# A change to a kernel

A Trainium2 kernel in Tile. Each change is traced through the code before it is run; then its result is given, and at the end why.

## The inputs

From the reference program:

~~~python
D_MODEL = 1024
BATCH = 1
SEQ = 512
DEPTH = 1
DEC_BATCH = 1
DEC_SEQ = 32
PAST_LEN = 128
CHUNK = 64
N_META = 16
D_MIX = D_MODEL
RET_HEADS = 4
RET_DK = 128
RET_DV = 128
MLA_HEADS = 4
MLA_NOPE = 128
MLA_ROPE = 64
MLA_V = 128
MLA_Q_LORA = 256
MLA_KV_LORA = 128
D_FF = 2816
ROPE_BASE = 10000.0
LN_EPS = 1e-5
RMS_EPS = 1e-6
Q_BLOCK = 128
DN_ALPHA = (2 * DEPTH) ** 0.25
DN_BETA = (8 * DEPTH) ** -0.25
OFF_KR = RET_HEADS * RET_DK
OFF_VR = 2 * RET_HEADS * RET_DK
OFF_GR = OFF_VR + RET_HEADS * RET_DV
OFF_CQ = OFF_GR + RET_HEADS * RET_DV
OFF_CKV = OFF_CQ + MLA_Q_LORA
OFF_KPE = OFF_CKV + MLA_KV_LORA
D_IN = OFF_KPE + MLA_ROPE
kernel_name = "hymba_retnet_mla_macaron_deepnorm_stream_step"
_drawn_inputs = setup_inputs
def setup_inputs(seed: int = 0) -> dict:
    key = jax.random.key(seed)
    ks = jax.random.split(key, 23)
    nrm = lambda k, shape, s=1.0: jax.random.normal(k, shape, jnp.float32) * s
    gain = lambda k, n: 1.0 + 0.02 * jax.random.normal(k, (n,), jnp.float32)
    return {
        "x_prompt": nrm(ks[0], (BATCH, SEQ, D_MODEL)),
        "x_sample": nrm(ks[1], (DEC_BATCH, DEC_SEQ, D_MODEL)),
        "cache_mla_ckv": nrm(ks[2], (DEC_BATCH, PAST_LEN, MLA_KV_LORA)),
        "cache_mla_kpe": nrm(ks[3], (DEC_BATCH, PAST_LEN, MLA_ROPE)),
        "state_ret": nrm(ks[4], (DEC_BATCH, RET_HEADS, RET_DK, RET_DV), 0.3),
        "meta_tokens": nrm(ks[5], (N_META, D_MODEL)),
        "ffn1_w_in": nrm(ks[6], (D_MODEL, 2 * D_FF), D_MODEL ** -0.5),
        "ffn1_w_out": nrm(ks[7], (D_FF, D_MODEL), DN_BETA * D_FF ** -0.5),
        "ln1_g": gain(ks[8], D_MODEL),
        "ln1_b": nrm(ks[9], (D_MODEL,), 0.02),
        "w_mix_in": nrm(ks[10], (D_MODEL, D_IN), D_MODEL ** -0.5),
        "ret_gn_g": gain(ks[11], RET_HEADS * RET_DV),
        "mla_q_norm_g": gain(ks[12], MLA_Q_LORA),
        "mla_w_uq": nrm(ks[13], (MLA_Q_LORA, MLA_HEADS * (MLA_NOPE + MLA_ROPE)), MLA_Q_LORA ** -0.5),
        "mla_kv_norm_g": gain(ks[14], MLA_KV_LORA),
        "mla_w_ukv": nrm(ks[15], (MLA_KV_LORA, MLA_HEADS * (MLA_NOPE + MLA_V)), MLA_KV_LORA ** -0.5),
        "w_mix_out": nrm(ks[16], (D_MIX, D_MODEL), DN_BETA * D_MIX ** -0.5),
        "ln2_g": gain(ks[17], D_MODEL),
        "ln2_b": nrm(ks[18], (D_MODEL,), 0.02),
        "ffn2_w_in": nrm(ks[19], (D_MODEL, 2 * D_FF), D_MODEL ** -0.5),
        "ffn2_w_out": nrm(ks[20], (D_FF, D_MODEL), DN_BETA * D_FF ** -0.5),
        "ln3_g": gain(ks[21], D_MODEL),
        "ln3_b": nrm(ks[22], (D_MODEL,), 0.02),
    }
def setup_inputs(seed=0):
    import zlib
    import numpy as np
    out = dict(_drawn_inputs(seed))
    spreads = {}
    factors = {'cache_mla_kpe': 2.852,
     'ret_gn_g': 8.0,
     'mla_q_norm_g': 8.0,
     'mla_kv_norm_g': 2.854,
     'ln2_g': 2.844,
     'ln2_b': 2.862,
     'ln3_g': 2.747,
     'ln3_b': 2.828}
    for name, (base, spread) in spreads.items():
        noise = np.random.default_rng([zlib.crc32(name.encode()), seed]).standard_normal(out[name].shape)
        drawn = base * np.exp(spread * noise) if base else spread * noise
        out[name] = __import__('jax').numpy.asarray(drawn.astype(out[name].dtype))
    for name, factor in factors.items():
        out[name] = (out[name] * factor).astype(out[name].dtype)
    return out
~~~

## The kernel

This version passes the check below. Parts that the changes do not touch are left out, as marked.

~~~python
import math
from contextlib import ExitStack
import numpy as np
import concourse.bass as bass
import concourse.tile as tile
from concourse import mybir
from concourse._compat import with_exitstack
F32 = mybir.dt.float32
F32R = mybir.dt.float32r
I32 = mybir.dt.int32
AF = mybir.ActivationFunctionType
ALU = mybir.AluOpType
AX = mybir.AxisListType
PSUM = bass.MemoryType.PSUM
P = 128
D = 1024
DFF = 2816
NM = 16
SEQ = 512
DEC = 32
PAST = 128
T = NM + SEQ + DEC
TQ = SEQ + DEC
KD = D // P
KF = DFF // P
NH = 4
ALPHA = 2.0 ** 0.25
LN_EPS = 1e-5
RMS_EPS = 1e-6
SC = 192.0 ** -0.5
DKS = 128.0 ** -0.5
NEG = -3.0e38
# ... lines 33 to 48 stand in the diff
class Weave:
    def __init__(self):
        self.t = 0.0
        self.tasks = []
    def spawn(self, prio, gen, after=0.0):
        self.tasks.append([prio, self.t + after, gen])
    def run(self):
        while self.tasks:
            best, soon = None, None
            for k in self.tasks:
                r = k[1]() if callable(k[1]) else k[1]
                if r is None:
# ... lines 61 to 76 left out
def trunk(ctx, tc, xa, xb, w1f, w1, w1o, wmix, wuq, wukv, wmo, w2, w2o, lnp, gng, qg, kvg,
          ckvc, kpec, st0, tabs, dmask, kdec, ident_d,
          o_y, o_ckv, o_kpe, o_ps, o_ss):
    nc = tc.nc
    lg = _gamma()
# ... lines 82 to 88 stand in the diff
    cnt = [0]
    def nm(s):
        cnt[0] += 1
# ... lines 92 to 97 stand in the diff
        return tmp.tile([P, NA], F32, tag="half", name=nm(s))[:, :n]
    def bank(s="ps"):
# ... lines 100 to 143 stand in the diff
    nc.vector.memset(table, 0.0)
    nc.scalar.copy(table[:, 0:1], table[:, 1:2])
# ... lines 146 to 167 stand in the diff
    ones = {}
    for n in (1024, 256, 128):
        ones[n] = cst.tile([P, P], F32, name=f"ones{n}")
# ... lines 171 to 175 left out
    lnt = cst.tile([P, 6, KD], F32, name="lnt")
    nc.sync.dma_start(lnt, lnp)
    for i in range(0, 6, 2):
        nc.vector.tensor_scalar(lnt[:, i], lnt[:, i], RS, None, ALU.mult)
# ... lines 180 to 187 left out
    def rsqrt(v, y, a, w):
# ... lines 189 to 194 left out
        nc.vector.scalar_tensor_tensor(a, a, -10.0 / 3.0, a, ALU.add, ALU.mult)
        nc.vector.scalar_tensor_tensor(y, a, 5.0, w, ALU.add, ALU.mult)
        return y
    def rsqrt_small(v, p, n):
        t = [sm.tile([P, 10], F32, tag=tag, name=nm(tag))[:p, :n] for tag in ("rs_y", "rs_a", "rs_w")]
        return rsqrt(v, *t)
    def diag(dg, r, p, n, scale=RS):
        return nc.vector.scalar_tensor_tensor(
            dg[:p, :n * p].rearrange("a (n b) -> a n b", n=n),
            ident[:p, :p].unsqueeze(1).broadcast_to([p, n, p]),
            scale,
            r.unsqueeze(2).broadcast_to([p, n, p]),
# ... lines 207 to 239 stand in the diff
            elif m == 1:
                self.s = tmp.tile([P, NA], F32R, tag="half", name=nm("lns"))[:, :n]
                nc.vector.tensor_tensor(out=self.s, in0=self.hi(0), in1=self.hi(1), op=ALU.add)
                wv.spawn(1, self.centre(), 4000.0)
        def centre(self):
            n = self.n
            ps = bank("lnc")
            mm(ps[:, :n], avg, self.s, True, True)
# ... lines 248 to 268 stand in the diff
                wv.spawn(0, self.finish(), 1500.0)
        def finish(self):
            n = self.n
            mu = bank("lnmu")
            mb = half(n, "lnmb")
            if self.wide:
                mm(mu[:, :n], ones[1024], self.d, True, True)
                st = bank("lnms")
                mm(st[:, :n], ones[1024], self.q, True, True)
                m2, r, ra, rw = [t[:, i, :n] for t in [tp.tile([P, 2, NA], F32, tag="big", name=nm("lnt"))
                                                       for _ in range(2)] for i in range(2)]
                nc.scalar.activation(m2, mu[:, :n], AF.Square)
# ... lines 281 to 283 left out
            else:
# ... lines 285 to 296 left out
                last = diag(dg, rsqrt_small(v, pt, 4), pt, 4, 1.0)
# ... lines 298 to 308 left out
            for m in range(8):
                g, b = lnt[:, 2 * li, m:m + 1], lnt[:, 2 * li + 1, m:m + 1]
                if m < 3 and self.wide:
                    nc.vector.tensor_tensor(self.hi(m), self.hi(m), mb, ALU.subtract)
                (nc.gpsimd if self.sink and self.wide and m > 5 else nc.vector).tensor_tensor(out=self.hi(m), in0=self.hi(m), in1=r, op=ALU.mult)
                if self.sink:
                    if m % 2 == 0:
                        fo = tp.tile([P, 2, NA], F32, tag="big", name=nm("fo"))
                    if m % 3 == 2:
                        nc.vector.tensor_scalar(fo[:, m % 2, :n], self.hi(m), g, b, ALU.mult, ALU.add)
                    else:
                        nc.scalar.activation(fo[:, m % 2, :n], self.hi(m), AF.Identity, bias=b, scale=g)
# ... lines 321 to 393 stand in the diff
    mix = [[None] * 8, [None] * 8]
    done = {}
    def rope(dst, src_ps, cs, cos, sin, blk):
        n = cs.stop - cs.start
        t = half(n, "rope")
        for a in range(0, P, 2 * blk):
            lo_, hi_ = slice(a, a + blk), slice(a + blk, a + 2 * blk)
            nc.vector.tensor_tensor(t[lo_], src_ps[hi_], sin[hi_, cs], ALU.mult)
# ... lines 402 to 407 stand in the diff
        for i, (ps, c) in enumerate(pieces):
            nc.vector.tensor_reduce(mx[:, i:i + 1], ps, AX.X, ALU.max, negate=True)
        if two:
            nc.vector.tensor_tensor(mx[:, 0:1], mx[:, 0:1], mx[:, 1:2], ALU.min)
        su = sm.tile([P, 2], F32, tag="su", name=nm("su"))
        n = 0
        for i, (ps, c) in enumerate(pieces):
            w = ps.shape[1]
            nc.scalar.activation(pr[:, c:c + w], ps, AF.Exp, bias=mx[:, 0:1], accum_out=su[:, i:i + 1])
            n += w
        if two:
            nc.vector.tensor_tensor(su[:, 0:1], su[:, 0:1], su[:, 1:2], ALU.add)
        rc = sm.tile([P, 1], F32, tag="rc", name=nm("rc"))
# ... lines 421 to 428 stand in the diff
        ws = [load_w(wmix[0], KD)]
        units = [("gate", 0), ("gate", 1), ("qkv", 0), ("qkv", 1), ("qkv", 2), ("qkv", 3), ("gate", 2), ("gate", 3)]
        seq = []
        for name, h in units:
            seq += [(wmix, 4 + 4 * h + u) for u in (range(3) if name == "qkv" else [3])]
        seq += [(wmo, 0), (wmo, 1), (wmo, 2)]
        ahead = []
        def fetch(n):
# ... lines 437 to 443 stand in the diff
        dm_sb = big(4 * P, "dm")
        nc.sync.dma_start(dm_sb, dmask[0])
        qd_sb = big(4 * P, "qd")
        nc.sync.dma_start(qd_sb, dmask[1])
        cc = cst.tile([P, PAST], F32, name="cc")
        nc.sync.dma_start(cc, ckvc)
        kc_pe = cst.tile([P, PAST], F32, name="kc_pe")
        nc.sync.dma_start(kc_pe, kpec)
        s0 = big(NH * P, "s0")
        nc.sync.dma_start(s0, st0)
        for hf in range(2):
            yield lns[hf].ready
            n, cs = own[hf].stop, both[hf]
            ps = [bank() for _ in range(4)]
            for g in ([0], [1], [2], [3]) if hf == 0 else ([0, 1], [2, 3]):
                if len(ws) < 4:
                    ws.append(load_w(wmix[len(ws)], KD))
                for k in range(KD):
                    for u in g:
                        c = live[hf] if u > 1 else own[hf]
                        mm3(ps[u][:, :c.stop - c.start], ws[u], k, xs[hf][k], c, k == 0, k == KD - 1)
                    if k % 4 == 3:
                        yield 0
                if 0 in g:
                    nc.scalar.copy(ckv[:, cs], ps[0][:, :n])
                if 1 in g:
                    rope(kpe[:, cs], ps[1][:, :n], cs, cos2, sin2, 32)
                for u in g:
# ... lines 472 to 479 stand in the diff
            fetch(1 if len(seq) > 12 else 3 if len(seq) < 4 else 2)
            for hf in range(2):
                ps = bank()
                n = cols[hf].stop - cols[hf].start
                for k in range(KD):
                    mm3(ps[:, :n], w, k, xs[hf][k], cols[hf], k == 0, k == KD - 1)
                    if k % 2:
# ... lines 487 to 499 stand in the diff
            st = bank("rms")
            pt = T // 5
            for j in range(5):
                c = slice(j * pt, j * pt + pt)
                mm(st[:pt, j:j + 1], sq[0][:, c], ones[128][:, 0:1], True, True)
            for j in range(5):
                c = slice(j * pt, j * pt + pt)
                mm(st[:pt, 5 + j:6 + j], sq[1][:, c], ones[256][:, 0:1], True, True)
            v = sm.tile([P, 10], F32, tag="rms_v", name=nm("rmsv"))[:pt]
            nc.vector.tensor_scalar(v, st[:pt, 0:10], RMS_EPS, None, ALU.add)
            r = rsqrt_small(v, pt, 10)
            dgs = []
            for i in range(2):
                dg = big(s="dg")
                diag(dg, r[:, 5 * i:5 * i + 5], pt, 5, RS * (SC if i else 1.0))
                dgs.append(dg)
            yield 3500.0
            for i, dg in enumerate(dgs):
                for c0, n in ((0, 4 * pt), (4 * pt, pt)):
                    ps = bank("bc")
                    mm(ps[:, :n], one1[:pt, :], dg[:pt, c0:c0 + n], True, True)
                    cs = slice(c0, c0 + n)
                    if i == 0:
                        nc.vector.scalar_tensor_tensor(ckv[:, cs], ckv[:, cs], kvg_sb, ps[:, :n], ALU.mult, ALU.mult)
                    else:
# ... lines 525 to 531 stand in the diff
                    split(cq[hf][i], slice(0, HQ), cqr[i][:, NM + hf * HQ:NM + hf * HQ + HQ])
            yield 2000.0
            kn = [big(s="kn") for _ in range(NH)]
# ... lines 535 to 547 stand in the diff
            for m in range(6):
                for hf in range(2):
                    cq_c = slice(NM + hf * HQ, NM + hf * HQ + HQ)
                    ps = bank()
                    for k in range(2):
                        mm3(ps[:, :HQ], wq[k], m, cq[hf][k], slice(0, HQ), k == 0, k == 1)
                    if m < NH:
                        nc.scalar.copy(qn[m][:, hq[hf]], ps[:, :HQ])
                    else:
                        rope(qr[m - NH][:, hq[hf]], ps[:, :HQ], cq_c, cos2, sin2, 32)
                    yield 0
            vt = []
            for a in [ckv[:, 0:NM], ckv[:, sa], cc] + [ckv[:, NM + P * j:NM + P * j + P] for j in range(4)]:
# ... lines 561 to 567 stand in the diff
            vmeta, vnew, vcache, vfr = vt[0], vt[1], vt[2], vt[3:]
            for h in range(NH):
                for hf in range(2):
                    mix[hf][NH + h] = pair("mix")
            yield from sample(qn, qr, kn, kcn, vmeta, vnew, vcache)
            def lane(hs):
                for h in hs:
                    for i in range(4):
                        yield from block(h, i, qn, qr, kn, vmeta, vfr)
                    done["mla", h] = wv.t + 1500.0
            for j, hs in enumerate(LANES[1:]):
                wv.spawn(3, lane(hs), LAT_LANE)
            yield from lane(LANES[0])
        def sample(qn, qr, kn, kcn, vmeta, vnew, vcache):
            ps = bank("sc")
            for h in range(NH):
                a = slice(32 * h, 32 * h + 32)
                pb = slice(64 * (h % 2), 64 * (h % 2) + 64)
# ... lines 586 to 592 left out
            ns = NM + DEC + PAST
# ... lines 594 to 615 left out
        def block(h, i, qn, qr, kn, vmeta, vfr):
            pb = slice(64 * (h % 2), 64 * (h % 2) + 64)
# ... lines 618 to 656 left out
        def retain(h, q, k, vv, gs):
# ... lines 658 to 663 left out
            for c in range(4):
                cs = slice(NM + P * c, NM + P * c + P)
# ... lines 666 to 671 left out
            xp = bank("xp")
# ... lines 673 to 683 left out
            for c in range(4):
                cs = slice(NM + P * c, NM + P * c + P)
# ... lines 686 to 700 left out
            for c in range(4):
                cs = slice(c * P, c * P + P)
# ... lines 703 to 716 left out
            for c in range(4):
                cs = slice(c * P, c * P + P)
# ... lines 719 to 725 left out
            for c in range(5):
                src, p = (o[:, c * P:c * P + P], P) if c < 4 else (os_, DEC)
# ... lines 728 to 747 left out
            nc.vector.tensor_tensor(g[:, SEQ:TQ], g[:, SEQ:TQ], ex[:, 0:DEC], ALU.mult)
            for hf in range(2):
                mix[hf][h] = pair("mix")
                split(mix[hf][h], slice(0, HQ), g[:, hq[hf]])
            done["ret", h] = wv.t + 2500.0
            yield 0
        wv.spawn(2, latents())
        gs = [None] * NH
        def gate(h):
            gs[h] = g = big(TQ, "g")
            yield from unit(lambda hf, ps: nc.scalar.activation(g[:, hq[hf]], ps, AF.Silu), live)
# ... lines 759 to 768 stand in the diff
        return ahead
    def mix_out(lns, ahead):
        order = [("ret", 0), ("ret", 1), ("ret", 2), ("mla", 0), ("mla", 1), ("mla", 2), ("mla", 3), ("ret", 3)]
        ws = ahead + [load_w(wmo[m], KD) for m in range(len(ahead), 4)]
        for hf in range(2):
            for m0 in (0, 4):
                if m0 == 0 and hf == 0:
                    ps = [bank() for _ in range(4)]
# ... lines 777 to 783 stand in the diff
                    for u in range(2):
                        lns[hf].add(u, ps[u])
                    for u in range(2, 4):
                        lns[hf].add(u, ps[u])
                else:
                    for m in range(m0, m0 + 4):
                        ps = bank()
                        for k in range(8):
                            mm3(ps[:, :HQ], ws[m], k, mix[hf][k], slice(0, HQ), k == 0, k == 7)
# ... lines 793 to 813 stand in the diff
def _tables():
# ... lines 815 to 821 stand in the diff
    sin1 = np.concatenate([np.sin(a1), -np.sin(a1)], 0)
    cos2 = np.concatenate([np.cos(a2)] * 4, 0)
    sin2 = np.concatenate([np.sin(a2), -np.sin(a2)] * 2, 0)
    tabs = np.stack([cos1, sin1, cos2, sin2]).astype(np.float32)
    i = np.arange(P, dtype=np.float64)
    rel = i[None, :] - i[:, None]
    dm = np.zeros((2, P, NH, P))
    for h in range(NH):
        dm[0, :, h] = np.where(rel >= 0, np.exp(lg[h] * np.maximum(rel, 0)) * DKS, 0.0)
        dm[1, :, h] = np.exp(lg[h] * (i + 1.0))[None, :]
    kd = np.zeros((P, NH, 3))
# ... lines 833 to 838 stand in the diff
    return np.ascontiguousarray(
        w.reshape(k // P, P, m // P, P).transpose(2, 1, 0, 3)).reshape(m // P, P, k // P * P)
def _cols(v):
    return np.ascontiguousarray(v.reshape(-1, P).T)
_OUTS = [("o_y", (KD, P, TQ)), ("o_ckv", (P, T)), ("o_kpe", (64, T)), ("o_ps", (NH, P, P)), ("o_ss", (NH, P, P))]
def kernel(**inp):
# ... lines 845 to 857 stand in the diff
    for h in range(NH):
        for u in range(4):
            cols.append(wm[:, 512 * u + P * h:512 * u + P * h + P])
    wmix = _tiles(np.concatenate(cols, 1))
    uq = a["mla_w_uq"].reshape(2, P, NH, 192)
    wuq = np.ascontiguousarray(np.concatenate(
        [uq[..., :128].reshape(2, P, 512), uq[..., 128:].reshape(2, P, 256)], -1))
    ukv = a["mla_w_ukv"].reshape(P, NH, 2, P)
    wukv = np.ascontiguousarray(ukv.transpose(0, 2, 1, 3)).reshape(P, 2 * NH * P)
    lnp = np.ascontiguousarray(np.stack(
        [_cols(a[n]) for n in ("ln1_g", "ln1_b", "ln2_g", "ln2_b", "ln3_g", "ln3_b")], 1))
# ... lines 869 to 876 stand in the diff
        "ckvc": np.ascontiguousarray(a["cache_mla_ckv"][0].T),
        "kpec": np.ascontiguousarray(np.concatenate([kpt, kpt], 0)),
        "st0": np.ascontiguousarray(a["state_ret"][0].transpose(1, 0, 2)).reshape(P, NH * P),
# ... lines 880 to 882 left out
    args = [nc.dram_tensor(f"in_{n}", v.shape, F32, kind="ExternalInput").ap() for n, v in ins.items()]
    args += [nc.dram_tensor(n, s, F32, kind="ExternalOutput").ap() for n, s in _OUTS]
    with tile.TileContext(nc) as tc:
# ... lines 886 to 893 stand in the diff
~~~

## The check

Each version is built for the chip and then run in the instruction-level simulator with its race detector on. The run must end, and the outputs must be finite and agree with the reference within bounds. A version can fail by a data race, a semaphore race, a deadlock, NaN or inf, wrong values, a read of memory that it has not written, or a refusal by the build. The simulator fills memory that was never written with NaN and refuses most reads of bytes that still belong to an earlier tile. Tile gives a tile its slot at its first write; tiles of one tag take their slots in the order in which the code first writes them, while other ready work may be reordered; a deadlock over slots is found when the kernel is built.

## Change 1, to the kernel above

~~~diff
--- before.py
+++ after.py
@@ -33,16 +33,23 @@
 MAGIC = 1595932665.0
 RS0, RS1 = 0.703952253, 2.38924456
 RS = -0.375 * RS0
-NBIG = 63
+NBIG = 45
 NHALF = 12
+NPART = 26
+NRAW = 4
 NWARM = 9
 WIDE = (False, False, True, False)
 LANES = ((0, 2), (1, 3))
 LAT_LANE = 4000.0
 LAT_SM, LAT_PK, LAT_R0, LAT_R1, LAT_R2, LAT_R3, LAT_G, LAT_LN = 5000.0, 1500.0, 2500.0, 2500.0, 3000.0, 4500.0, 1500.0, 5500.0
 NA = 288
-NB = T - NA
+HB = T // 2
+HM = NM // 2
+TW = T + HM
 HQ = TQ // 2
+KQ = KD // 2
+NFIRST = 4
+GROUPS = (8, 8, 6)
 def _gamma():
     lg = np.log(1.0 - np.exp2(-5.0 - np.arange(NH, dtype=np.float32))).astype(np.float32)
     return lg.astype(np.float64)
@@ -82,7 +89,9 @@
     wv = Weave()
     cst = ctx.enter_context(tc.tile_pool(name="cst", bufs=1))
     tp = ctx.enter_context(tc.tile_pool(name="tp", bufs=NBIG))
-    wp = ctx.enter_context(tc.tile_pool(name="wp", bufs=4))
+    wp = ctx.enter_context(tc.tile_pool(name="wp", bufs=NRAW))
+    wk = ctx.enter_context(tc.tile_pool(name="wk", bufs=NPART))
+    xp_ = ctx.enter_context(tc.tile_pool(name="xp", bufs=2 * KD))
     tmp = ctx.enter_context(tc.tile_pool(name="tmp", bufs=NHALF))
     sm = ctx.enter_context(tc.tile_pool(name="sm", bufs=4))
     pp = ctx.enter_context(tc.tile_pool(name="pp", bufs=8, space=PSUM))
@@ -92,6 +101,8 @@
         return f"{s}_{cnt[0]}"
     def big(n=T, s="t"):
         return tp.tile([P, 2 * NA], F32, tag="big", name=nm(s))[:, :n]
+    def part(dt=F32, s="w"):
+        return wk.tile([P, 4 * P], dt, tag="part", name=nm(s))
     def pair(s="t"):
         return tp.tile([P, 2, NA], F32R, tag="big", name=nm(s))
     def half(n=NA, s="h"):
@@ -100,44 +111,42 @@
         return pp.tile([P, 512], F32, tag="ps", name=nm(s))
     def f32(ap):
         return ap.bitcast(F32)
-    def mm(out, lhsT, rhs, start, stop):
+    def mm(out, lhsT, rhs, start, stop, more=False):
         n = rhs.shape[-1]
-        nc.tensor.matmul(out, lhsT, rhs, start=start, stop=stop)
-        wv.t += max(25.0, n / 2.4 + 2.5) if rhs.dtype == F32R else max(58.0, n / 0.6 + 5.0)
+        nc.tensor.matmul(out, lhsT, rhs, start=start, stop=stop, skip_group_check=more)
+        wv.t += max(110.0, n / 2.4 + 11.7) if rhs.dtype == F32R else max(98.0, n / 0.6 + 8.0)
     def tr(out, in_, idt):
         nc.tensor.transpose(out, in_, idt)
         wv.t += max(58.0, idt.shape[-1] / 1.2)
-    def load_w(src, nb, wide=False):
-        raw = wp.tile([P, 8 * P], F32, tag="wr", name=nm("wr"), bufs=3)
+    def load_raw(src, nb):
+        raw = wp.tile([P, 8 * P], F32, tag="wr", name=nm("wr"))
         nc.sync.dma_start(raw[:, :nb * P], src)
-        if wide:
-            ts = [pair("ww") for _ in range((nb + 1) // 2)]
-            for i, t in enumerate(ts):
-                n = min(2, nb - 2 * i) * P
-                r = raw[:, 2 * i * P:2 * i * P + n]
-                nc.scalar.copy(t[:, 0, :n], r)
-                nc.vector.tensor_tensor(t[:, 1, :n], r, f32(t[:, 0, :n]), ALU.subtract)
-            def get(b):
-                c = slice(b % 2 * P, b % 2 * P + P)
-                return ts[b // 2][:, 0, c], ts[b // 2][:, 1, c]
-            return get
-        hi = wp.tile([P, 8 * P], F32R, tag="wh", name=nm("wh"))
-        lo = wp.tile([P, 8 * P], F32R, tag="wl", name=nm("wl"))
-        nc.scalar.copy(hi[:, :nb * P], raw[:, :nb * P])
-        for c in (slice(0, nb // 2 * P), slice(nb // 2 * P, nb * P)):
-            nc.vector.tensor_tensor(out=lo[:, c], in0=raw[:, c], in1=f32(hi[:, c]), op=ALU.subtract)
-        return lambda b: (hi[:, b * P:b * P + P], lo[:, b * P:b * P + P])
-    def mm3(ps, w, b, x, cs, start, stop):
+        return raw
+    def rounded(src, n=4 * P, early=False):
+        hi, lo = [tp.tile([P, 2 * NA], F32R, tag="big", name=nm(s)) if early else part(F32R, s) for s in ("wh", "wl")]
+        nc.scalar.copy(hi[:, :n], src)
+        nc.vector.tensor_tensor(out=lo[:, :n], in0=src, in1=f32(hi[:, :n]), op=ALU.subtract)
+        return hi, lo
+    def load_w(src, nb, early=False):
+        raw = load_raw(src, nb)
+        ts = []
+        for c in range(0, nb, 4):
+            n = min(4, nb - c) * P
+            ts.append(rounded(raw[:, c * P:c * P + n], n, early))
+        def get(b):
+            c = slice(b % 4 * P, b % 4 * P + P)
+            return ts[b // 4][0][:, c], ts[b // 4][1][:, c]
+        return get
+    def mm3(ps, w, b, x, cs, start, stop, more=False):
         wh, wl = w(b)
-        mm(ps, wh, x[:, 0, cs], start, False)
-        mm(ps, wh, x[:, 1, cs], False, False)
-        mm(ps, wl, x[:, 0, cs], False, stop)
+        mm(ps, wh, x[:, 0, cs], start, False, more)
+        mm(ps, wh, x[:, 1, cs], False, False, more)
+        mm(ps, wl, x[:, 0, cs], False, stop, more)
     def split(x, cs, src, eng=None):
         nc.scalar.copy(x[:, 0, cs], src)
         (eng or nc.vector).tensor_tensor(out=x[:, 1, cs], in0=src, in1=f32(x[:, 0, cs]), op=ALU.subtract)
+    xr = [[xp_.tile([P, NA], F32, tag="xr", name=nm("xr")) for _ in range(KD)] for _ in range(2)]
     xs = [[None] * KD, [None] * KD]
-    first_h = [wp.tile([P, 8 * P], F32R, tag="wh", name=nm("wh")) for _ in range(4)]
-    first_l = [wp.tile([P, 8 * P], F32R, tag="wl", name=nm("wl")) for _ in range(4)]
     warm = cst.tile([P, P], F32, name="warm")
     nc.vector.memset(warm, 0.0)
     table = cst.tile([P, 2], F32, name="table")
@@ -146,22 +155,18 @@
     wps = bank("warm")
     for _ in range(NWARM):
         nc.tensor.matmul(wps[:, :P], warm, warm, start=True, stop=True)
+    first = []
     for k in range(KD):
-        q, c = divmod(k, 2)
-        c = slice(c * 4 * P, (c + 1) * 4 * P)
         raw = big(4 * P, "w0")
         tc.keep_in_program_order(nc.sync.dma_start(raw, w1f[k]))
-        t = half(s="xin")
-        tc.keep_in_program_order(nc.sync.dma_start(t, xa[k]))
+        tc.keep_in_program_order(nc.sync.dma_start(xr[0][k][:, :HB], xa[k]))
         xs[0][k] = pair("x")
-        split(xs[0][k], slice(0, NA), t, nc.gpsimd if k % 2 else nc.vector)
-        nc.scalar.copy(first_h[q][:, c], raw)
-        nc.vector.tensor_tensor(first_l[q][:, c], raw, f32(first_h[q][:, c]), ALU.subtract)
+        split(xs[0][k], slice(0, HB), xr[0][k][:, :HB], nc.gpsimd if k % 2 else nc.vector)
+        first.append(rounded(raw, early=True))
     for k in range(KD):
-        t = half(s="xin")
-        last_in = tc.keep_in_program_order(nc.sync.dma_start(t[:, :NB], xb[k]))
+        last_in = tc.keep_in_program_order(nc.sync.dma_start(xr[1][k][:, :HB], xb[k]))
         xs[1][k] = pair("x")
-        split(xs[1][k], slice(0, NB), t[:, :NB], nc.gpsimd)
+        split(xs[1][k], slice(0, HB), xr[1][k][:, :HB], nc.gpsimd)
     ctx.enter_context(tc.issue_after(last_in.ins))
     ident = cst.tile([P, P], F32, name="ident")
     nc.sync.dma_start(ident, ident_d)
@@ -207,33 +212,27 @@
             ALU.mult, ALU.mult,
         )
     class LayerNorm:
-        def __init__(self, xt, cs, ln_i, eps, scale, wide, sink=None, quick=False):
-            self.xt, self.cs, self.n, self.ln_i, self.eps, self.scale = xt, cs, cs.stop - cs.start, ln_i, eps, scale
+        def __init__(self, x, xt, cs, ln_i, eps, scale, wide, sink=None, quick=False):
+            self.x, self.xt, self.cs, self.n, self.ln_i, self.eps, self.scale = x, xt, cs, cs.stop - cs.start, ln_i, eps, scale
             self.sink = sink
             self.wide = wide
             self.quick = quick
             self.done = None
-            self.y = [None] * KD
+            self.scaled = [False] * KD
+            self.sq = [None] * KD
             self.c = None
             self.added = 0
         def hi(self, m):
-            return self.y[m][:, 0, :self.n]
-        def lo(self, m):
-            return self.y[m][:, 1, :self.n]
-        def prep(self, m):
-            self.y[m] = tp.tile([P, 2, NA], F32, tag="big", name=nm("y"))
-            xh, xl = f32(self.xt[m][:, 0, self.cs]), f32(self.xt[m][:, 1, self.cs])
-            nc.vector.scalar_tensor_tensor(self.lo(m), xl, self.scale, self.c, ALU.mult, ALU.subtract)
-            nc.vector.scalar_tensor_tensor(self.hi(m), xh, self.scale, self.lo(m), ALU.mult, ALU.add)
+            return self.x[m][:, self.cs]
+        def part(self, m, ps):
+            if self.scaled[m]:
+                nc.vector.tensor_tensor(self.hi(m), self.hi(m), ps[:, :self.n], ALU.add)
+            else:
+                nc.vector.scalar_tensor_tensor(self.hi(m), self.hi(m), self.scale, ps[:, :self.n], ALU.mult, ALU.add)
+            self.scaled[m] = True
         def add(self, m, ps):
             n = self.n
-            if self.y[m] is None:
-                self.y[m] = tp.tile([P, 2, NA], F32, tag="big", name=nm("y"))
-                xh, xl = f32(self.xt[m][:, 0, self.cs]), f32(self.xt[m][:, 1, self.cs])
-                nc.vector.scalar_tensor_tensor(self.hi(m), xl, self.scale, ps[:, :n], ALU.mult, ALU.add)
-                nc.vector.scalar_tensor_tensor(self.hi(m), xh, self.scale, self.hi(m), ALU.mult, ALU.add)
-            else:
-                nc.vector.tensor_tensor(self.hi(m), self.hi(m), ps[:, :n], ALU.add)
+            self.part(m, ps)
             self.added += 1
             if self.c is not None:
                 self.moments(m)
@@ -248,21 +247,23 @@
             self.c = half(n, "lnc")
             nc.scalar.copy(self.c, ps[:, :n])
             for m in range(8):
-                if self.y[m] is None:
-                    self.prep(m)
+                if self.scaled[m]:
+                    nc.vector.tensor_tensor(self.hi(m), self.hi(m), self.c, ALU.subtract)
                 else:
-                    nc.vector.tensor_tensor(self.hi(m), self.hi(m), self.c, ALU.subtract)
+                    nc.vector.scalar_tensor_tensor(self.hi(m), self.hi(m), self.scale, self.c, ALU.mult, ALU.subtract)
+                    self.scaled[m] = True
             for m in range(self.added):
                 self.moments(m)
             yield 0
         def moments(self, m):
             n = self.n
-            nc.scalar.activation(self.lo(m), self.hi(m), AF.Square)
+            self.sq[m] = half(n, "lnsq")
+            nc.scalar.activation(self.sq[m], self.hi(m), AF.Square)
             if m == 1:
                 self.d, self.q = half(n, "lnd"), half(n, "lnq")
             if m:
                 first = m == 1
-                for i, (acc, part) in enumerate(((self.d, self.hi), (self.q, self.lo))):
+                for i, (acc, part) in enumerate(((self.d, self.hi), (self.q, lambda i: self.sq[i]))):
                     e = nc.vector if m == 7 or self.quick and i == 0 else nc.gpsimd
                     e.tensor_tensor(out=acc, in0=part(0) if first else acc, in1=part(m), op=ALU.add)
             if m == 7:
@@ -321,73 +322,160 @@
                     if m % 2:
                         self.sink(m, fo[:, :, :n])
                 else:
-                    nc.scalar.activation(self.lo(m), self.hi(m), AF.Identity, bias=b, scale=g)
+                    nc.scalar.activation(self.hi(m), self.hi(m), AF.Identity, bias=b, scale=g)
                     self.xt[m] = pair("x")
-                    split(self.xt[m], self.cs, self.lo(m), nc.gpsimd if m % 2 else nc.vector)
+                    split(self.xt[m], slice(0, n), self.hi(m), nc.gpsimd if m % 2 else nc.vector)
             self.done = wv.t + LAT_LN
             yield 0
         def ready(self):
             return self.done
-    def ffn(first, groups, wi, wo, cols, lns, ready=(None, None)):
-        ns = [c.stop - c.start for c in cols]
+    def quads(j, wi):
+        g, u = load_raw(wi(2 * j), KD), load_raw(wi(2 * j + 1), KD)
+        a11, a12, a21, a22 = g[:, :4 * P], g[:, 4 * P:], u[:, :4 * P], u[:, 4 * P:]
+        s1, s2, s4 = part(s="s1"), part(s="s2"), part(s="s4")
+        e = nc.gpsimd
+        e.tensor_tensor(out=s1, in0=a21, in1=a22, op=ALU.add)
+        e.tensor_tensor(out=s2, in0=s1, in1=a11, op=ALU.subtract)
+        e.tensor_tensor(out=a21, in0=a11, in1=a21, op=ALU.subtract)
+        e.tensor_tensor(out=s4, in0=a12, in1=s2, op=ALU.subtract)
+        return a11, a12, {"s1": s1, "s2": s2, "s3": a21, "s4": s4, "a22": a22}
+    def ffn(first, wi, wo, cs, lns, ready=(None, None)):
+        n = cs[0].stop - cs[0].start
+        s_ = slice(0, n)
         h = [[None] * KF, [None] * KF]
-        def glu(j, hf, pg, pu):
-            n = ns[hf]
-            s = half(n, "sil")
-            nc.scalar.activation(s, pg[:, :n], AF.Silu)
-            nc.vector.tensor_tensor(s, s, pu[:, :n], ALU.mult)
+        ts = {}
+        def col(x, k, hf):
+            return x[hf][k][:, cs[hf]]
+        def sums():
+            for b in range(KQ):
+                b11, b21, b12, b22 = col(xr, b, 0), col(xr, b + KQ, 0), col(xr, b, 1), col(xr, b + KQ, 1)
+                t1, t2, t3, t4 = [half(n, "ts") for _ in range(4)]
+                for t, x, y, e in ((t1, b12, b11, nc.gpsimd), (t3, b22, b12, nc.vector), (t2, b22, t1, nc.gpsimd),
+                                   (t4, b21, t2, nc.vector)):
+                    e.tensor_tensor(out=t, in0=x, in1=y, op=ALU.subtract)
+                for name, t, e in (("t1", t1, nc.vector), ("t3", t3, nc.gpsimd), ("t2", t2, nc.vector), ("t4", t4, nc.gpsimd)):
+                    ts[name, b] = pair("ts")
+                    split(ts[name, b], s_, t, e)
+        def right(name, b):
+            if name[0] == "t":
+                return ts[name, b]
+            return xs[int(name[2]) - 1][b if name[1] == "1" else b + KQ]
+        def product(ps, w, name, start=True):
+            for b in range(KQ):
+                c = slice(b * P, b * P + P)
+                mm3(ps[:, :n], lambda _: (w[0][:, c], w[1][:, c]), 0, right(name, b), s_, start and b == 0, b == KQ - 1, not start)
+        def keep(hf, j, sil, up):
+            nc.vector.tensor_tensor(sil, sil, up, ALU.mult)
             h[hf][j] = pair("h")
-            split(h[hf][j], slice(0, n), s)
-        for hf in range(2):
-            if ready[hf]:
-                yield ready[hf]
-            for g in groups:
-                ps = {u: bank() for u in g}
-                for k in range(KD):
-                    for u in g:
-                        w, b = first(k, u)
-                        mm3(ps[u][:, :ns[hf]], w, b, xs[hf][k], cols[hf], k == 0, k == KD - 1)
-                    if k % 2 or len(g) == 4:
+            split(h[hf][j], s_, sil, nc.gpsimd)
+        def silu(ps):
+            t = half(n, "sil")
+            nc.scalar.activation(t, ps, AF.Silu)
+            return t
+        def rest(j, t1, sil0, p2, f):
+            w = {i: rounded(f[i]) for i in ("s2", "s1", "s3", "s4")}
+            pb = bank()
+            product(pb, w["s2"], "t2")
+            nc.vector.tensor_tensor(t1, t1, pb[:, :n], ALU.add)
+            yield 0
+            pc = bank()
+            product(pc, w["s1"], "t1")
+            y5 = half(n, "y5")
+            nc.vector.tensor_tensor(y5, t1, pc[:, :n], ALU.add)
+            yield 0
+            pd = bank()
+            product(pd, w["s3"], "t3")
+            c22 = half(n, "c22")
+            nc.vector.tensor_tensor(c22, y5, pd[:, :n], ALU.add)
+            yield 0
+            pe = bank()
+            product(pe, w["s4"], "b22")
+            nc.vector.tensor_tensor(y5, y5, pe[:, :n], ALU.add)
+            nc.scalar.activation(y5, y5, AF.Silu)
+            keep(1, j, y5, c22)
+            yield 0
+            if sil0 is None:
+                sil0 = p2()
+                yield 0
+            product(pd, rounded(f["a22"]), "t4", False)
+            nc.vector.tensor_tensor(t1, t1, pd[:, :n], ALU.add)
+            keep(0, j, sil0, t1)
+            yield 0
+        def early():
+            if ready[0]:
+                yield ready[0]
+            ps = [bank() for _ in range(4)]
+            t1 = {}
+            for k in range(KD):
+                for u in range(4):
+                    w, b = first(k, u)
+                    mm3(ps[u][:, :n], w, b, xs[0][k], s_, k == 0 or u > 1 and k == KQ, k == KD - 1 or u > 1 and k == KQ - 1, u > 1 and k >= KQ)
+                yield 0
+                if k == KQ - 1:
+                    for u in (2, 3):
+                        t1[u - 1] = big(NA, "t1")[:, :n]
+                        nc.scalar.copy(t1[u - 1], ps[u][:, :n])
+            sil0 = {u - 1: silu(ps[u][:, :n]) for u in (2, 3)}
+            sil = silu(ps[0][:, :n])
+            keep(0, 0, sil, ps[1][:, :n])
+            if ready[1]:
+                yield ready[1]
+            sums()
+            ps = [bank() for _ in range(2)]
+            for k in range(KD):
+                for u in range(2):
+                    w, b = first(k, u)
+                    mm3(ps[u][:, :n], w, b, xs[1][k], s_, k == 0, k == KD - 1)
+                yield 0
+            sil = silu(ps[0][:, :n])
+            keep(1, 0, sil, ps[1][:, :n])
+            for j in (1, 2):
+                yield from rest(j, t1[j], sil0[j], None, quads(j, wi)[2])
+        def column(j):
+            a11, a12, f = quads(j, wi)
+            pa = bank()
+            product(pa, rounded(a11), "b11")
+            t1 = half(n, "t1")
+            nc.scalar.copy(t1, pa[:, :n])
+            yield 0
+            w2 = rounded(a12)
+            def p2():
+                product(pa, w2, "b21", False)
+                return silu(pa[:, :n])
+            yield from rest(j, t1, None, p2, f)
+        def out(k0, nk, last):
+            def load(m):
+                return load_w(wo[m, :, k0 * P:(k0 + nk) * P], nk)
+            def products(ps, w, hf):
+                for k in range(nk):
+                    mm3(ps[:, :n], w, k, h[hf][k0 + k], s_, k == 0, k == nk - 1)
+                    if k % 4 == 3:
                         yield 0
-                for u in g[::2]:
-                    glu(u // 2, hf, ps[u], ps[u + 1])
-        for j in range(2, KF):
-            ws = [load_w(wi(2 * j + i), KD) for i in range(2)]
-            for hf in range(2):
-                ps = [bank(), bank()]
-                for u in range(2):
-                    for k in range(KD):
-                        mm3(ps[u][:, :ns[hf]], ws[u], k, xs[hf][k], cols[hf], k == 0, k == KD - 1)
-                        if k % 4 == 3:
-                            yield 0
-                glu(j, hf, ps[0], ps[1])
-        def load_o(m, u):
-            nb = min(8, KF - u * 8)
-            return load_w(wo[m, :, u * 8 * P:(u * 8 + nb) * P], nb)
-        def part(ps, w, u, hf):
-            for kk in range(min(8, KF - u * 8)):
-                k = u * 8 + kk
-                mm3(ps[:, :ns[hf]], w, kk, h[hf][k], slice(0, ns[hf]), k == 0, k == KF - 1)
-                if kk % 4 == 3:
-                    yield 0
-        for m in range(6):
-            ps = [bank(), bank()]
-            for u in range(3):
-                w = load_o(m, u)
+            add = (lambda l: l.add) if last else (lambda l: l.part)
+            for m in range(6 if last else 8):
+                w = load(m)
                 for hf in range(2):
-                    yield from part(ps[hf], w, u, hf)
-            for hf in range(2):
-                lns[hf].add(m, ps[hf])
-        for hf in range(2):
-            for m in (6, 7):
-                ps = bank()
-                for u in range(3):
-                    yield from part(ps, load_o(m, u), u, hf)
-                lns[hf].add(m, ps)
-    both = [slice(0, NA), slice(NA, T)]
-    own = [slice(0, NA), slice(0, NB)]
-    live = [slice(NM, NA), slice(0, NB)]
-    live_t = [slice(NM, NA), slice(NA, T)]
+                    ps = bank()
+                    yield from products(ps, w, hf)
+                    add(lns[hf])(m, ps)
+            if last:
+                for hf in range(2):
+                    for m in (6, 7):
+                        ps = bank()
+                        yield from products(ps, load(m), hf)
+                        lns[hf].add(m, ps)
+        yield from early()
+        j, k0 = 3, 0
+        for g, nk in enumerate(GROUPS):
+            while j < k0 + nk:
+                yield from column(j)
+                j += 1
+            yield from out(k0, nk, g == len(GROUPS) - 1)
+            k0 += nk
+    both = [slice(HM, HM + HB), slice(HM + HB, TW)]
+    own = [slice(0, HB), slice(0, HB)]
+    live = [slice(HM, HB), slice(0, HQ)]
+    live_t = [slice(NM, HM + HB), slice(HM + HB, T)]
     hq = [slice(0, HQ), slice(HQ, TQ)]
     fr = slice(NM, NM + SEQ)
     sa = slice(NM + SEQ, T)
@@ -402,6 +490,8 @@
             nc.vector.tensor_tensor(t[hi_], src_ps[lo_], sin[lo_, cs], ALU.mult)
         nc.vector.tensor_tensor(dst, src_ps, cos[:, cs], ALU.mult)
         nc.gpsimd.tensor_tensor(out=dst, in0=dst, in1=t, op=ALU.add)
+    def wrap(t):
+        nc.gpsimd.tensor_copy(t[:, 0:HM], t[:, T:TW])
     def softmax(pr, pieces):
         two = len(pieces) == 2
         mx = sm.tile([P, 2], F32, tag="mx", name=nm("mx"))
@@ -421,8 +511,8 @@
         nc.vector.reciprocal(rc, su[:, 0:1])
         nc.vector.tensor_scalar(pr[:, :n], pr[:, :n], rc, None, ALU.mult)
     def mixer(lns):
-        ckv = big(s="ckv")
-        kpe = big(s="kpe")
+        ckv = big(TW, s="ckv")
+        kpe = big(TW, s="kpe")
         cqr = [big(s="cqr") for _ in range(2)]
         for t in cqr:
             nc.gpsimd.memset(t[:, 0:NM], 1.0)
@@ -437,7 +527,7 @@
             while seq and len(ahead) < n:
                 t, i = seq.pop(0)
                 ahead.append(load_w(t[i], KD))
-        rt = [big(s="rt") for _ in range(4)]
+        rt = [big(TW, s="rt") for _ in range(4)]
         for i in range(4):
             nc.sync.dma_start(rt[i], tabs[i])
         cos1, sin1, cos2, sin2 = rt
@@ -472,8 +562,10 @@
                     if u > 1:
                         nc.scalar.copy(cqr[u - 2][:, live_t[hf]], ps[u][:, :HQ])
                 if hf and 0 in g:
+                    wrap(ckv)
                     fetch(2)
-        nc.sync.dma_start(o_kpe, kpe[0:64])
+        wrap(kpe)
+        nc.sync.dma_start(o_kpe, kpe[0:64, :T])
         def unit(evac, cols=own):
             fetch(2)
             w = ahead.pop(0)
@@ -487,13 +579,12 @@
                         yield 0
                 evac(hf, ps[:, :n])
         def latents():
-            wk = wp.tile([P, 8 * P], F32, tag="wr", name=nm("wr"), bufs=3)
-            nc.sync.dma_start(wk, wukv)
+            wk = load_raw(wukv, KD)
             wq = [load_w(wuq[i], 6) for i in range(2)]
             sq = []
             for t in (ckv, cqr[0], cqr[1]):
                 s = big(s="sq")
-                nc.scalar.activation(s, t, AF.Square)
+                nc.scalar.activation(s, t[:, :T], AF.Square)
                 sq.append(s)
             nc.gpsimd.tensor_tensor(out=sq[1], in0=sq[1], in1=sq[2], op=ALU.add)
             yield 3000.0
@@ -525,7 +616,7 @@
                         for q in range(2):
                             nc.vector.scalar_tensor_tensor(cqr[q][:, cs], cqr[q][:, cs], qg_sb[:, q:q + 1],
                                                            ps[:, :n], ALU.mult, ALU.mult)
-            nc.sync.dma_start(o_ckv, ckv)
+            nc.sync.dma_start(o_ckv, ckv[:, :T])
             cq = [[pair("cq") for _ in range(2)] for _ in range(2)]
             for hf in range(2):
                 for i in range(2):
@@ -535,13 +626,14 @@
             for h in range(NH):
                 for hf in range(2):
                     ps = bank()
-                    mm(ps[:, :own[hf].stop], wk[:, h * P:h * P + P], ckv[:, both[hf]], True, True)
-                    nc.scalar.copy(kn[h][:, both[hf]], ps[:, :own[hf].stop])
+                    c = slice(hf * HB, hf * HB + HB)
+                    mm(ps[:, :HB], wk[:, h * P:h * P + P], ckv[:, c], True, True)
+                    nc.scalar.copy(kn[h][:, c], ps[:, :HB])
                     yield 0
             pc = bank()
             for h in range(NH):
                 mm(pc[:, h * P:h * P + P], wk[:, h * P:h * P + P], cc, True, True)
-            kcn = big(NH * P, "kcn")
+            kcn = part(s="kcn")
             nc.scalar.copy(kcn, pc)
             qn = [big(TQ, "qn") for _ in range(NH)]
             qr = [big(TQ, "qr") for _ in range(2)]
@@ -561,7 +653,7 @@
                 m = a.shape[1]
                 ps = bank()
                 mm(ps[:m, :], a, wk[:, NH * P:], True, True)
-                vv = big(NH * P, "vt")
+                vv = part(s="vt")
                 nc.scalar.copy(vv[:m], ps[:m, :])
                 vt.append(vv)
                 yield 0
@@ -759,10 +851,12 @@
             nc.gpsimd.tensor_scalar(out=g, in0=g, scalar1=gn_sb[:, h:h + 1], scalar2=RS, op0=ALU.mult, op1=ALU.mult)
             done["gate", h] = wv.t + LAT_G
         def qkv(h):
-            q, k, vv = big(s="q"), big(s="k"), big(s="v")
+            q, k, vv = big(s="q"), big(TW, s="k"), big(TW, s="v")
             yield from unit(lambda hf, ps: rope(q[:, live_t[hf]], ps, live_t[hf], cos1, sin1, 64), live)
             yield from unit(lambda hf, ps: rope(k[:, both[hf]], ps, both[hf], cos1, sin1, 64))
+            wrap(k)
             yield from unit(lambda hf, ps: nc.scalar.copy(vv[:, both[hf]], ps))
+            wrap(vv)
             wv.spawn(1, retain(h, q, k, vv, gs))
         for name, h in units:
             yield from (qkv(h) if name == "qkv" else gate(h))
@@ -777,7 +871,7 @@
                     for i, key in enumerate(order):
                         yield lambda: done.get(key)
                         if i == 5:
-                            ws += [load_w(wmo[m], KD, True) for m in range(4, 8)]
+                            ws += [load_w(wmo[m], KD) for m in range(4, 8)]
                         k = key[1] + (0 if key[0] == "ret" else NH)
                         for u in range(4):
                             mm3(ps[u][:, :HQ], ws[u], k, mix[hf][k], slice(0, HQ), i == 0, i == 7)
@@ -793,21 +887,21 @@
                             if k % 4 == 3:
                                 yield 0
                         lns[hf].add(m, ps)
-        return [load_w(w2[m], KD) for m in range(4)]
+        return [load_w(w2[m], KD, True) for m in (0, 1, 2, 4)]
     def program():
-        tail = [slice(NM, NA), slice(0, NB)]
-        l1 = [LayerNorm(xs[hf], own[hf], 0, 4.0 * LN_EPS, 2.0 * ALPHA, WIDE[0]) for hf in range(2)]
+        tail = [slice(HM, HB), slice(0, HQ)]
+        l1 = [LayerNorm(xr[hf], xs[hf], own[hf], 0, 4.0 * LN_EPS, 2.0 * ALPHA, WIDE[0]) for hf in range(2)]
         def first1(k, u):
-            c = slice((k % 2 * 4 + u) * P, (k % 2 * 4 + u + 1) * P)
-            return lambda b: (first_h[k // 2][:, c], first_l[k // 2][:, c]), 0
-        yield from ffn(first1, [range(4)], lambda i: w1[i - 4], w1o, own, l1)
+            c = slice(u * P, u * P + P)
+            return lambda b: (first[k][0][:, c], first[k][1][:, c]), 0
+        yield from ffn(first1, lambda i: w1[i], w1o, own, l1)
         ahead = yield from mixer(l1)
-        l2 = [LayerNorm(xs[hf], tail[hf], 1, LN_EPS, ALPHA, WIDE[1], None, True) for hf in range(2)]
+        l2 = [LayerNorm(xr[hf], xs[hf], tail[hf], 1, LN_EPS, ALPHA, WIDE[1], None, True) for hf in range(2)]
         ws = yield from mix_out(l2, ahead)
         def sink(hf):
             return lambda m, y: nc.sync.dma_start(o_y[m - 1:m + 1, :, hq[hf]].rearrange("k p n -> p k n"), y)
-        l3 = [LayerNorm(xs[hf], tail[hf], 2, 4.0 * LN_EPS, 2.0 * ALPHA, WIDE[2 + hf], sink(hf)) for hf in range(2)]
-        yield from ffn(lambda k, u: (ws[u], k), [range(2), range(2, 4)], lambda i: w2[i], w2o, tail, l3, [l.ready for l in l2])
+        l3 = [LayerNorm(xr[hf], None, tail[hf], 2, 4.0 * LN_EPS, 2.0 * ALPHA, WIDE[2 + hf], sink(hf)) for hf in range(2)]
+        yield from ffn(lambda k, u: (ws[u], k), lambda i: w2[i], w2o, tail, l3, [l.ready for l in l2])
     wv.spawn(5, program())
     with tc.manual_schedule(engines={mybir.EngineType.PE}):
         wv.run()
@@ -815,7 +909,8 @@
     lg = _gamma()
     def ang(d):
         inv = (10000.0 ** (-np.arange(0, d, 2, dtype=np.float32) / np.float32(d))).astype(np.float32)
-        pos = np.concatenate([np.arange(NM + SEQ), NM + PAST + np.arange(DEC)]).astype(np.float32)
+        meta, rest = np.arange(NM), np.concatenate([np.arange(NM, NM + SEQ), NM + PAST + np.arange(DEC)])
+        pos = np.concatenate([meta[HM:], meta[:HM], rest, meta[HM:]]).astype(np.float32)
         return (inv[:, None] * pos[None, :]).astype(np.float32).astype(np.float64)
     a1, a2 = ang(128), ang(64)
     cos1 = np.concatenate([np.cos(a1)] * 2, 0)
@@ -833,6 +928,7 @@
     for h in range(NH):
         for n, c in enumerate((P, NM, DEC)):
             kd[:c, h, n] = np.exp(lg[h] * (c - 1.0 - i[:c])) * DKS
+        kd[:NM, h, 1] = np.roll(kd[:NM, h, 1], HM)
     return tabs, dm.reshape(2, P, NH * P).astype(np.float32), kd.astype(np.float32), np.eye(P, dtype=np.float32)
 def _tiles(w):
     k, m = w.shape
@@ -845,13 +941,14 @@
     import concourse.bacc as bacc
     from concourse.bass_utils import run_bass_kernel_spmd
     a = {k: np.asarray(v) for k, v in inp.items()}
-    xa = np.concatenate([a["meta_tokens"], a["x_prompt"][0], a["x_sample"][0]], 0)
+    meta = a["meta_tokens"]
+    xa = np.concatenate([meta[:HM], a["x_prompt"][0], a["x_sample"][0], meta[HM:]], 0)
     def inter(w):
         t = _tiles(w)
         return np.ascontiguousarray(t.reshape(2, KF, P, D).transpose(1, 0, 2, 3)).reshape(2 * KF, P, D)
     xt = xa.T.reshape(KD, P, T)
     w1 = inter(a["ffn1_w_in"])
-    w1f = np.ascontiguousarray(w1[:4].reshape(4, P, KD, P).transpose(2, 1, 0, 3)).reshape(KD, P, 4 * P)
+    w1f = np.ascontiguousarray(w1[[0, 1, 2, 4]].reshape(4, P, KD, P).transpose(2, 1, 0, 3)).reshape(KD, P, 4 * P)
     wm = a["w_mix_in"]
     kp = wm[:, 2432:2496]
     cols = [wm[:, 2304:2432], kp, kp, wm[:, 2048:2304]]
@@ -869,8 +966,8 @@
     kpt = a["cache_mla_kpe"][0].T
     tabs, dmask, kdec, eye = _tables()
     ins = {
-        "xa": np.ascontiguousarray(xt[:, :, :NA]), "xb": np.ascontiguousarray(xt[:, :, NA:]),
-        "w1f": w1f, "w1": np.ascontiguousarray(w1[4:]), "w1o": _tiles(a["ffn1_w_out"]), "wmix": wmix,
+        "xa": np.ascontiguousarray(xt[:, :, :HB]), "xb": np.ascontiguousarray(xt[:, :, HB:]),
+        "w1f": w1f, "w1": w1, "w1o": _tiles(a["ffn1_w_out"]), "wmix": wmix,
         "wuq": wuq, "wukv": wukv, "wmo": _tiles(a["w_mix_out"]),
         "w2": inter(a["ffn2_w_in"]), "w2o": _tiles(a["ffn2_w_out"]), "lnp": lnp,
         "gng": _cols(a["ret_gn_g"]), "qg": _cols(a["mla_q_norm_g"]), "kvg": _cols(a["mla_kv_norm_g"]),
@@ -886,8 +983,9 @@
         trunk(tc, *args)
     r = run_bass_kernel_spmd(nc, [{f"in_{n}": v for n, v in ins.items()}], core_ids=[0]).results[0]
     y = r["o_y"].transpose(2, 0, 1).reshape(TQ, D)
-    ckv = r["o_ckv"].T
-    kpe = r["o_kpe"].T
+    ckv = np.roll(r["o_ckv"].T[:NM], HM, 0), r["o_ckv"].T[NM:]
+    kpe = np.roll(r["o_kpe"].T[:NM], HM, 0), r["o_kpe"].T[NM:]
+    ckv, kpe = np.concatenate(ckv, 0), np.concatenate(kpe, 0)
     c = np.ascontiguousarray
     return (c(y[None, :SEQ]), c(y[None, SEQ:]), c(ckv[None, :NM + SEQ]), c(kpe[None, :NM + SEQ]), r["o_ps"][None],
             c(ckv[None, NM + SEQ:]), c(kpe[None, NM + SEQ:]), r["o_ss"][None])
~~~

### Trace

**Step 1. Hunks in order.**
- Constants: NBIG 63→45, NPART 26, NRAW 4, HB=280, HM=8, TW=568, KQ=4, GROUPS (8,8,6).
- Pools: `wk` (tag "part", 2048 B), `xp_` (16 "xr" tiles), `wr` four slots.
- Helpers: `mm` passes `skip_group_check`; `load_raw`, `rounded`, `load_w`, `mm3` are rewritten.
- Input loads: x stays in `xr`; the first weights go to `big` tiles.
- LayerNorm: works in place on `xr`, squares go to `half`.
- `ffn`: Winograd form with `early`, `column`, `rest`, `out`.
- Slices, `wrap`, mixer widths, `kcn`/`vt` move to "part".
- `mix_out`, `program`, host packing: order 0, 1, 2, 4 of the first tiles; the meta tokens are split in halves.

**Step 2. Space.** In bytes per partition: big 45·2304=103,680; part 26·2048=53,248; wr 4·4096=16,384; xr 16·1152=18,432; half 12·1152=13,824. The sum is 205,568. The old sum was 63·2304+11·4096+13,824=204,032, so growth is 1,536. The Trainium skill's SBUF page gives about 208 KiB, which leaves about 7,300 for `cst` and `sm`. Printed constants: ones 1536, warm 512, table 8, ident 512, lnt 192, cc 512, kc_pe 512, about 3.8 KB; `one1` and `avg`, if 512 each, make about 4.8 KB. Printed `sm` tags, four slots each, come to about 1.4 KB. That fits by roughly 1 KB, but several constants lie in left-out lines, so the total cannot be formed exactly.

**Step 3. Column layout.** Does each half hold 280 columns with the right tokens? Half 0 is meta 0..7 and prompt 0..271; half 1 is prompt 272..511, 32 sample columns, meta 8..15: 240+32+8=280. Mixer tiles use 8:288 and 288:568. `wrap` copies 560:568 to 0:8, so columns 0..15 hold meta 8..15 then 0..7. `pos` has 8+8+544+8=568 entries in that order; the roll of `kd[:NM, h, 1]` by 8 matches it, and the host rolls `ckv` and `kpe` back. `live` [8:280] and [0:272] pair with `live_t` [16:288] and [288:560], both 272 wide. `wrap(ckv)` is traced after both copies into `ckv`, `wrap(kpe)` after both ropes. TW=568 fits in the 576-wide tile. Closed.

**Step 4. In-place LayerNorm.** Can `sums()` read an `xr` already scaled? It is traced inside `early()`, before the first `out(0, 8, False)` calls `l.part`. At the first `part`, `scaled[m]` is False and hi becomes scale·x+ps; later groups add. In the last group `added` reaches 2, `centre` is spawned, c is subtracted from all eight, and later adds accumulate on the centred value. `finish` writes `hi(m)` in place, then splits to `slice(0, n)`: LN1 uses columns 0:280, LN2 puts 272 at 0:272, which the second ffn reads through `s_`, while `col` reads `xr` at `cs`. Widths agree. Any use in the left-out finish lines cannot be checked.

**Step 5. Slots of "big" in the ffn.** Steady state: ts 16, h of one group 8·2=16, and xs. `right` names only b11, b21, b22, so xs[1][0..3] die after `early`: 12 remain. 16+16+12=44 of 45. At `sums()`: xs 16, first 16, t1 2, h 1 = 35, so ten of sixteen ts tiles fit at once. The rest wait for `first` or xs[1][0..3], whose last readers are the half-1 matmuls; those need two banks and no big slot. No cycle there.

**Step 6. Slots of "part".** A column allocates s1, s2, s4, three rounded pairs by the time s2 is used, then three more and a22: at most 3+14=17 of 26. In `mix_out` four 8-block weights hold 16, and five `vt` tiles may still live; the second batch waits for their release, which depends on attention matmuls that take no part slot. No cycle is visible.

**Step 7. Winograd algebra.** s1=a21+a22, s2=s1−a11, s3=a11−a21, s4=a12−s2; t1=b12−b11, t2=b22−t1, t3=b22−b12, t4=b21−t2. With U2=a11·b11+s2·t2: y5=U2+s1·t1, c22=y5+s3·t3, C12=y5+s4·b22, C21=U2+s3·t3+a22·t4. The code forms exactly these. The in-place s3 write into a21 comes after s1 has read it.

**Step 8. Accumulating again after a read.** In `column`, `product(pa, rounded(a11), "b11")` starts at b=0; `t1` copies `pa`; then `product(pa, w2, "b21", False)` passes `start and b == 0` = False throughout, so the bank gains a12·b21. The PSUM page says that vector and scalar accesses leave the has_written bits alone, so this adds, and silu receives C11=a11·b11+a12·b21. `pd` works likewise.

**Step 9. Does `early` form the same C11?** For u=2, 3 (gate tiles of j=1, 2; w1f picks indices 2 and 4) the call is
`mm3(ps[u][:, :n], w, b, xs[0][k], s_, k == 0 or u > 1 and k == KQ, k == KD - 1 or u > 1 and k == KQ - 1, u > 1 and k >= KQ)`.
- k=0: start True, three products into the bank.
- k=3: stop True; `nc.scalar.copy(t1[u - 1], ps[u][:, :n])` takes a11·b11, correct.
- k=4: `u > 1 and k == KQ` is True, so start is True. `mm3` gives that to its first `mm`.
- k=5..7: start False, adding to what k=4 left.

By the skill's PSUM page a starting matmul clears the bits of the bank and overwrites. So after k=7 the bank holds only a12·b21.

Does anything add t1 back? `sil0 = {u - 1: silu(ps[u][:, :n]) for u in (2, 3)}` reads the bank alone. `rest(j, t1[j], sil0[j], None, ...)` skips p2 since sil0 is not None, and ends in `keep(0, j, sil0, t1)`. Nothing restores a11·b11. `more` reaches only `skip_group_check` and does not alter start.

**Step 10. Size of the error.** h[0][1] and h[0][2] use silu of half the gate sum: 256 of 2816 hidden features for all 280 first-half tokens, in ffn1, and again in ffn2 for 272 tokens, where the same `early` runs. Each affected feature is wrong by an amount comparable to itself. That puts an error of about 0.3 of the ffn output's spread into the residual, a few percent of the normalised value, far above the rounding that the hi/lo splitting protects. Values stay finite.

**Step 11. Weighing.** Space and slot waits remain possible but show no printed failure, and every bank read-then-write is between tracked accesses of one tile. The forecast is a run that ends with finite, wrong outputs.

Verdict before the run: it gives wrong values (chance of passing: 4 in 100).

### Result

The version deadlocked.

~~~text
DeadlockException: Deadlock detected!
Tile wh_1525_7957 (needed by I-7959, InstTensorCopy from kernel.py::127) is waiting for a slot of tag 'part' of pool 'wk' (bufs=26); all of that tag's slots are held by wh_1451_7591, wh_1453_7595, wh_1456_7601, wh_1458_7605, wh_1475_7703, wh_1477_7707, wh_1501_7845, wh_1503_7849, wh_1513_7933, wh_1515_7937, wh_1518_7943, wh_1520_7947, wh_1523_7953, wl_1452_7592, wl_1454_7596, wl_1457_7602, wl_1459_7606, wl_1476_7704, wl_1478_7708, wl_1502_7846, wl_1504_7850, wl_1514_7934, wl_1516_7938, wl_1519_7944, wl_1521_7948, wl_1524_7954.
Tile wr_1598_8515 (needed by I-8516, InstDMACopy from kernel.py::123) is waiting for a slot of tag 'wr' of pool 'wp' (bufs=4); all of that tag's slots are held by wr_1522_7951, wr_1527_7961, wr_1588_8495, wr_1593_8505.
If the tiles on a line above must be live at the same time, raise bufs= for their tag or give some of them another tag.
  line 982, in kernel: with tile.TileContext(nc) as tc:
~~~

## Trying a fix

`wh_1525` waits for one of 26 'part' slots; thirteen wh/wl pairs hold them all. Each eight-block `load_w` takes four: `mix_out`'s first weights hold 1451-1459, 1475-1478 and 1501-1504 (16), the next 1513-1521 (8), and `wr_1522`'s first pair 2. The change dropped `True` from `load_w(wmo[m], KD, True)`, moving sixteen tiles from 'big'. With `hf` outermost, `ws[0..3]` must outlive half 0's products with `ws[4..7]`: 32 slots. `wr_1522` and `wr_1527` keep their raws; `wr_1598`, a `w2` load, waits behind. The first four weights must be freed first; exchanging the loops does that without sixteen tiles in a 'big' pool cut to 45. Step 9 holds too: `early` restarts gate banks at `k == KQ`, dropping a11·b11, so start must be `k == 0`.

~~~diff
--- before.py
+++ after.py
@@ -410,5 +410,5 @@
                 for u in range(4):
                     w, b = first(k, u)
-                    mm3(ps[u][:, :n], w, b, xs[0][k], s_, k == 0 or u > 1 and k == KQ, k == KD - 1 or u > 1 and k == KQ - 1, u > 1 and k >= KQ)
+                    mm3(ps[u][:, :n], w, b, xs[0][k], s_, k == 0, k == KD - 1 or u > 1 and k == KQ - 1, u > 1 and k >= KQ)
                 yield 0
                 if k == KQ - 1:
@@ -865,6 +865,6 @@
         order = [("ret", 0), ("ret", 1), ("ret", 2), ("mla", 0), ("mla", 1), ("mla", 2), ("mla", 3), ("ret", 3)]
         ws = ahead + [load_w(wmo[m], KD) for m in range(len(ahead), 4)]
-        for hf in range(2):
-            for m0 in (0, 4):
+        for m0 in (0, 4):
+            for hf in range(2):
                 if m0 == 0 and hf == 0:
                     ps = [bank() for _ in range(4)]
~~~

Both halves now finish with `ws[0..3]` before any product needs `ws[4..7]`, so sixteen slots come free on products that need no further weight; `wr` then drains. The gate banks keep a11·b11 and add a12·b21, as `column` does. No pool grows. The two norms now overlap more in 'half', much as after an ffn. The second ffn's slots and left-out finish lines remain the risk, though the first ffn has the same shape, so a pass is likely. Chance of passing: 77 in 100.

The patched version passed the check.

The run confirms both edits together: the build ends and the outputs agree. Neither hunk was run alone, and the patched version was not run on a chip. The exchange gives up finishing half 0's eight products before half 1's. Loading the weights again for half 1 is another place to mend. That `wr_1598` is a `w2` load is inferred from name order.

## Why change 1 failed

Tiles of one tag that the fixed PE order needs live together must fit in its `bufs`. The rule comes from the code and the message. Before the change `True` sent the second batch to `pair("ww")`, outside the four-deep `wh` and `wl` tags. For the second fault, a matmul with start True clears the bank's bits and overwrites, by the Trainium skill's PSUM page; `start=False` keeps the first product.

On a chip. The build stops while the instructions are being ordered, so no program exists and nothing reaches a chip.

The trace in hindsight. The wrong step is 6: "the second batch waits for their release, which depends on attention matmuls that take no part slot. No cycle is visible." It looked only at the `vt` tiles and never added the second batch to the first, although half 1 reads the first again. Step 1 passed over the removed `True`, and step 11 ranked slot waits as showing "no printed failure", though a deadlock at build comes before any wrong value.

Steps 9 and 10 found a second fault in the code. The first run stopped at build, so its wrong values were never shown; the patched version mends it as well, and its pass does not test that line alone. The sum 205,568 in step 2 and the totals in step 5 stand on recount.

To carry over. When a change moves tiles to another tag, cuts that tag's `bufs`, or drops the argument that sent some of them elsewhere, count the tag's tiles that stay live over the whole loop nest, including operands reread in a later half, against `bufs`.
